# A change to a kernel

A Trainium2 kernel in raw Bass. Each change is traced through the code before it is run; then its result is given, and at the end why.

## The inputs

From the reference program:

~~~python
D_MODEL = 2048
BATCH = 1
SEQ = 512
DEPTH = 2
N_MIXERS = 2
ROPE_THETA = 500000.0
NORM_EPS = 1e-6
BLOCK = 128
POS_OFFSET_MAX = 1024
NEG_INF = -1e30
MLA_HEADS = 16
MLA_Q_RANK = 512
MLA_KV_RANK = 512
MLA_NOPE = 128
MLA_ROPE = 64
MLA_V = 128
MLA_WIDTH = MLA_HEADS * MLA_V
MLA_IN = MLA_Q_RANK + MLA_KV_RANK + MLA_ROPE + MLA_WIDTH
SWA_Q_HEADS = 32
SWA_KV_HEADS = 4
SWA_GROUP = SWA_Q_HEADS // SWA_KV_HEADS
SWA_HEAD_DIM = 64
SWA_WINDOW = 128
SWA_ROPE_DIM = SWA_HEAD_DIM // 4
SWA_WIDTH = SWA_Q_HEADS * SWA_HEAD_DIM
SWA_KV_WIDTH = SWA_KV_HEADS * SWA_HEAD_DIM
SWA_IN = SWA_WIDTH + 2 * SWA_KV_WIDTH + SWA_WIDTH
N_MLA = (DEPTH + 1) // 2
N_SWA = DEPTH // 2
DEPTH_2 = 1
CHUNK = 64
D_MIX = D_MODEL
SB_WIDTH = D_MIX // 2
LRU_WIDTH = D_MIX - SB_WIDTH
SB_HEAD_DIM = 128
SB_HEADS = SB_WIDTH // SB_HEAD_DIM
LRU_BLOCKS = 8
LRU_BLOCK_DIM = LRU_WIDTH // LRU_BLOCKS
CONV_WIDTH = 4
LRU_C = 8.0
Q_BLOCK = 128
EPS = 1e-6
D_IN = 4 * SB_WIDTH + 2 * LRU_WIDTH
def setup_inputs(seed=0):
    out = dict(first_inputs(seed))
    for name, value in second_inputs(seed + 1).items():
        if name != "x":
            out[name + "_2"] = value
    return out
def setup_inputs(seed=0):
    import zlib
    import numpy as np
    out = dict(_drawn_inputs(seed))
    spreads = {}
    factors = {'layer_norm': 3.785,
     'mla_q_norm': 8.0,
     'mla_kv_norm': 7.579,
     'swa_sinks': 6.419,
     'norm_gain_2': 5.326,
     'q_norm_gain_2': 8.0,
     'k_norm_gain_2': 8.0,
     'conv_b_2': 9.647,
     'lru_b_a_2': 64.0,
     'lru_b_x_2': 64.0}
    for name, (base, spread) in spreads.items():
        noise = np.random.default_rng([zlib.crc32(name.encode()), seed]).standard_normal(out[name].shape)
        drawn = base * np.exp(spread * noise) if base else spread * noise
        out[name] = __import__('jax').numpy.asarray(drawn.astype(out[name].dtype))
    for name, factor in factors.items():
        out[name] = (out[name] * factor).astype(out[name].dtype)
    return out
~~~

## The kernel

This version passes the check below. Parts that the changes do not touch are left out, as marked.

~~~python
from contextlib import ExitStack
import numpy as np
import concourse.bass as bass
from concourse import mybir
from concourse.alu_op_type import AluOpType as ALU
F32 = mybir.dt.float32
F32R = mybir.dt.float32r
I32 = mybir.dt.int32
ACT = mybir.ActivationFunctionType
AX = mybir.AxisListType
P = 128
S = 512
D = 2048
KC = D // P
NB = S // P
# ... lines 16 to 35 left out
GATHER = 2 * 7 * P
# ... lines 37 to 40 left out
PHASES = {"load": (1, 0, 0), "in": (1, 1, 9), "mla": (H1 + 1, H1, 2), "out1": (KC // 2 - 1, KC // 2, 2),
          "angles2": (1, 0, 0), "norm2": (1, 0, 0), "kv": (1, 1, 4), "swa": (PAIRS + 1, PAIRS, 2),
# ... lines 43 to 47 left out
    at = 0
# ... lines 49 to 62 left out
BEFORE = {1: ("mla", H1, 0), 2: ("swa", PAIRS, 1), 3: ("stick", H3, 5)}
# ... lines 64 to 68 left out
STEPS = {
    "load": {
        "A": ("hi0 hi1 hi2 hi3 hi4 hi5 hi6 hi7 hi8 hi9 hi10 hi11 hi12 hi13 hi14 hi15 sq0 sq1 sq2 sq3 sq4 sq5 sq6 "
              "sq7 sq8 sq9 sq10 sq11 sq12 sq13 sq14 sq15").split(),
        "V": ("zeros lo0 lo1 lo2 lo3 lo4 lo5 lo6 lo7 lo8 lo9 lo10 lo11 lo12 lo13 lo14 lo15 pos sum1 sum2 sum3 sum4 "
              "sum5 sum6 sum7 sum8 sum9 sum10 sum11 sum12 sum13 sum14 sum15").split(),
        "G": "zero".split(),
    },
    "in": {
        "T": "norm norms fold norm_tok".split(),
        "A": ("root hi0 sq0 hi1 sq1 hi2 sq2 table rope_sin hi3 sq3 hi4 sq4 rope_cos hi5 sq5 hi6 sq6 hi7 sq7 k_low "
              "kt_hi root_kv kr_hi root_tok").split(),
        "V": ("rstd ev0 lo0 z1 z2 ev1 lo1 a00 a01 a02 a03 a04 a05 a06 a07 r0 ev2 lo2 ev3 lo3 scaled ev4 lo4 ev5 lo5 "
              "ev6 lo6 ev7 lo7 k_sum0 k_sum1 ev8 kt_lo rkv kr_lo rstd_tok scale").split(),
        "G": "sum0 sum1 sum2 sum3 sum4 sum5 sum6 sum7".split(),
    },
    "mla": {
        "T": "s3 s2 s1 s0 t3 t2 t1 t0 values pv".split(),
        "A": "exp3 exp2 exp1 exp0 pt_hi3 pt_hi2 pt_hi1 pt_hi0 tanh turned_hi0 turned_hi1 qa_hi qb_hi v_hi0 v_hi1 v_hi2 v_hi3 kn_hi qn_hi".split(),
        "V": ("mask3 top3 minus3 mask2 top2 mask1 top1 mask0 top0 minus inv3 norm3 inv0 norm2 norm1 norm0 turned pt_lo3 "
              "pt_lo2 pt_lo1 pt_lo0 gate v_lo0 v_lo1 v_lo2 v_lo3 q_cos q_sin0 q_sin1 q_sin2 q_sin3 qr kn_ev qa_lo "
              "qb_lo kn_lo qn_lo y silu").split(),
        "G": "turned_lo0 turned_lo1".split(),
    },
    "out1": {
        "A": "sq0 sq1".split(),
        "V": "x0 x1".split(),
        "G": "sum0 sum1".split(),
    },
    "angles2": {
        "B": "cos sin".split(),
        "W": "pos sinks a00 a01 a02 a03 a04 a05 a06 a07 r0 a10 a11 a12 a13 a14 a15 a16 a17 r1".split(),
    },
    "norm2": {
        "A": "hi0 hi1 hi2 hi3 hi4 hi5 hi6 hi7 hi8 hi9 hi10 hi11 sq0 hi12 hi13 hi14 hi15 sq1".split(),
        "V": "lo0 lo1 lo2 lo3 lo4 lo5 lo6 lo7 lo8 lo9 lo10 lo11 x0 x1 lo12 lo13 lo14 lo15".split(),
        "G": "sum0 sum1".split(),
    },
    "kv": {
        "T": "norm dup0 dup1 dup2 dup3 rstd_tok v0 v1".split(),
        "A": "root dup k_hi0 k_hi1 kd_hi0 kd_hi1 kd_hi2 kd_hi3 v_hi0 v_hi1".split(),
        "V": ("rstd ev0 k_lo0 ev1 k_lo1 ev2 k_sin0 k_cos0 kr0 kd_lo0 k_sin1 k_cos1 kr1 kd_lo1 k_sin2 k_cos2 kr2 "
              "kd_lo2 k_sin3 k_cos3 kr3 kd_lo3 ev3 scale v_lo0 v_lo1").split(),
    },
    "swa": {
        "T": "s00 s01 s10 s11 pv_prev0 pv_prev1 t00 t01 t10 t11 pv0 pv1".split(),
        "A": ("exp00 exp01 exp02 exp03 sink0 exp10 exp11 exp12 exp13 sink1 norm0 norm1 tanh low_prev0 low_prev1 pt_hi00 "
              "pt_hi01 pt_hi10 pt_hi11 q_hi0 q_hi1 turned_hi y_low0 y_low1").split(),
# ... lines 117 to 123 stand in the diff
        "V": "x0 x1".split(),
        "G": "sum0 sum_f0 sum1 sum_f1".split(),
    },
    "norm3": {
        "T": "norm norm_b".split(),
        "A": ("hi0 hi1 hi2 hi3 hi4 hi5 hi6 hi7 hi8 hi9 hi10 hi11 sq0 sq_f0 hi12 hi13 hi14 hi15 sq1 sq_f1 root "
              "root_b ones abs exp").split(),
        "V": ("gains lo0 lo1 lo2 lo3 lo4 lo5 lo6 lo7 lo8 lo9 lo10 lo11 x0 x1 lo12 lo13 lo14 lo15 rstd mean_a mean_b "
              "rstd_a rstd_b rate0 rate1 rate2 rate3 rate4 rate5 rate6 rate7 rate8 rate9 rate10 rate11 rate12 "
              "rate13 rate14 rate15 rate16 rate17 rate18 rate19 rate20 rate21 rate22").split(),
        "G": "sum0 sum_f0 sum1 sum_f1".split(),
    },
    "stick": {
        "T": "z3 z2 z1 z0 t3 t2 t1 t0 lru pv q_norm k_norm vt".split(),
        "A": ("tanh_s abs3 exp3 abs2 exp2 abs1 exp1 abs0 exp0 ln3 ln2 ln1 ln0 weights3 tanh_e weights2 pt_hi3_e "
              "pt_hi2_e weights1 weights0 xc_hi w_hi pt_hi3 pt_hi2 pt_hi1 pt_hi0 tanh_l turned_hi tanh_r tanh_i q_sq q_sq_hi "
              "a tanh_a m q_root q_hi k_sq k_sq_hi k_root k_hi v_hi").split(),
        "V": ("gate silu_s sp3 seen3 after3 log_w3 masked3 sp2 seen2 after2 log_w2 masked2 sp1 seen1 after1 log_w1 "
              "masked1 sp0 seen0 after0 log_w0 masked0 pt_lo3_e pt_lo2_e xl_ev conv0 conv1 conv2 conv3 turned xc_lo w_lo "
              "pt_lo3 pt_lo2 pt_lo1 pt_lo0 silu_e gl_ev silu_l turned_lo log_a q_ev y q_sq_lo a2 m2 ix u h y_lru q_rms qn "
              "k_ev q_lo k_sq_lo v_ev k_rms kn k_lo v_lo").split(),
    },
    "out3": {
        "V": "old0 x0 old1 x1".split(),
    },
}
ENGINES = "TAVGBW"
class Steps:
    def __init__(self, table):
        self.table = table
        self.base = {}
        total = {e: 0 for e in ENGINES}
        for phase, (bodies, _, _) in PHASES.items():
            for e in ENGINES:
                self.base[phase, e] = total[e]
                total[e] += bodies * len(table.get(phase, {}).get(e, []))
    def value(self, phase, step, body):
        engine, name = step.split(".")
        names = self.table[phase][engine]
        return self.base[phase, engine] + body * len(names) + names.index(name) + 1
class Program:
    def __init__(self, eng, me, sems, steps):
        self.eng, self.me, self.sems, self.steps = eng, me, sems, steps
        self.names, self.count, self.skipped, self.name = [], 0, 0, None
    def body(self, phase, i):
# ... lines 169 to 171 left out
        assert isinstance(i, int) or not self.skipped or not self.names, (phase, self.me)
    def at(self, step, body=None, phase=None):
        return (self.sems[step[0]],
                self.steps.value(phase or self.name, step, self.i if body is None else body))
# ... lines 176 to 182 left out
def lin(const, per, i):
    return const + i * per if per and not (isinstance(i, int) and i == 0) else const
def first_pieces(phases):
    at, found = 0, []
# ... lines 187 to 192 left out
class Tile:
    def __init__(self, phase, i, k=0, odd=None):
        at = 0
# ... lines 196 to 199 left out
        self.phase, self.i, self.k = phase, i, k
        self.per, self.at = PHASES[phase][2], at + k
# ... lines 202 to 204 left out
        self.static_first = self.per == 0 or isinstance(i, int) and i == 0
        self.odd = i % 2 == 1 if isinstance(i, int) else odd
# ... lines 207 to 211 left out
    def order(self, p):
        if self.phase in OUTPUTS and not (isinstance(self.i, int) and self.i == 0) or self.at < 2:
# ... lines 214 to 219 left out
    def piece_slot(self, p):
        n = self.base() + self.order(p) + (0 if self.phase in OUTPUTS and isinstance(self.i, int) and self.i == 0
# ... lines 222 to 233 left out
    def raw_free(self):
        natural = 2 * PIECES - 1 if self.at == 2 else PIECES * (self.at - 1)
        if self.phase in OUTPUTS and isinstance(self.i, int) and self.i == 1:
            return self.base() + PIECES * (self.k + 1)
        if self.phase in OUTPUTS and not (isinstance(self.i, int) and self.i == 0):
            return lin(self.base() + 2 * PIECES - 1 + self.k - SPLIT, PIECES * self.per, self.i)
        if self.phase in ("kv", "stick") and self.k == 0 and (self.per == 0 or isinstance(self.i, int) and self.i == 0):
# ... lines 241 to 280 left out
def build(nc, x, positions, sinks, params, consts, w, out):
# ... lines 282 to 285 left out
    with ExitStack() as ctx:
        def sb(name, shape, dt=F32, scope=ctx):
            return scope.enter_context(nc.sbuf_tensor(name, shape, dt))
        turned, gathered = sb("turned", [P, GATHER]), sb("gathered", [P, GATHER])
# ... lines 290 to 335 left out
        with ExitStack() as scope:
# ... lines 337 to 340 left out
            pair = sb("pair", [P, NB, 2, HD2], F32R, scope)
# ... lines 342 to 346 left out
            s_pT_hi, s_pT_lo = sb("s_pT_hi", [P, 2 * 7 * P], F32R, scope), sb("s_pT_lo", [P, 2 * 7 * P], F32R, scope)
# ... lines 348 to 415 left out
        def weight_dmas(tile):
# ... lines 417 to 430 left out
            name, col = {
# ... lines 432 to 435 left out
                "swa": ("swa_w_in", (i * P if k == 0 else C_GATE2 + i * P)),
# ... lines 437 to 463 left out
        def split(buf, tile, p):
            n = 2 * V1 if tile.phase == "mla" and tile.k == 1 and tile.odd and p in VALUES else P
            return buf[:, tile.piece_slot(p), :].rearrange("p (c n) -> p c n", n=n)
# ... lines 467 to 496 left out
        def multiply(q, tile, p, psum, a_hi, a_lo, chunk, start, stop, before=lambda chunk: None,
                     chunks=range(PIECE // P), counted=1):
# ... lines 499 to 509 left out
        def multiply_tile(q, tile, psum, before=lambda chunk: None):
# ... lines 511 to 514 left out
        def copy_hi(q, out, in_, step, scale=1.0, rest=False):
            q.eng.activation(out, in_, ACT.Copy if isinstance(scale, float) else ACT.Identity,
                             scale=scale).then_inc(*q.did(step, rest))
        def sub_lo(q, out, in_, hi_part, step):
            q.eng.tensor_tensor(out, in_, hi_part.bitcast(F32), ALU.subtract).then_inc(*q.did(step))
# ... lines 520 to 523 left out
        def loop(eng, a, b, step=1):
# ... lines 525 to 534 left out
        def sync_program(eng):
            q = Program(eng, "S", sems, steps)
# ... lines 537 to 547 left out
            for k in range(2, 9):
                load_tile(eng, Tile("in", 0, k))
            attention_dmas(q, "mla", 1)
            output_dmas(q, 1, "kv")
            q.body("norm2", 0)
            spill(q, 1)
            for k in range(2, 4):
                load_tile(eng, Tile("kv", 0, k))
            eng.wait_ge(s_spill, 64)
            q.eng.wait_ge(*q.at(f"A.hi{KC - 1}"))
            q.eng.wait_ge(*q.at(f"V.lo{KC - 1}"))
            eng.dma_start(s_con[:, :], consts[:, NCON:NCON + NSCON]).then_inc(s_scon, 16)
            attention_dmas(q, "swa", 2)
            output_dmas(q, 2, "stick")
            q.body("norm3", 0)
            spill(q, 2)
            eng.wait_ge(s_spill, 128)
            q.eng.wait_ge(*q.at(f"A.hi{KC - 1}"))
            q.eng.wait_ge(*q.at(f"V.lo{KC - 1}"))
            eng.dma_start(d_con[:, :], consts[:, CONST["strict"].start:CONST["strict01"].stop]).then_inc(s_dcon, 16)
            stick_dmas(q)
            output_dmas(q, 3, None)
        def spill(q, n):
            for part in range(4):
                if part == 3:
                    q.eng.wait_ge(*q.at("V.x1", phase=f"norm{n + 1}", body=0))
                else:
                    q.eng.wait_ge(*q.at("V.x1", phase=f"out{n}", body=2 * part + 1))
                q.eng.dma_start(x_dram[4 * part:4 * part + 4].rearrange("c p s -> p c s"),
                                xT[:, 4 * part:4 * part + 4, :]).then_inc(s_spill, 16)
        def store_y(q, phase, body, tile_at):
            q.eng.wait_ge(*q.at("V.y" if phase == "mla" else "V.y_prev", body=body, phase=phase))
            q.eng.dma_start(y_dram[tile_at], (y_out if phase == "mla" else s_y)[:, 0, :]).then_inc(s_ystore, 16)
        def load_y(q, n, part):
            attention, units, last = BEFORE[n]
            stores = sum(BEFORE[m][1] - 1 for m in range(1, n)) + (4 * part + 4 if n < 3 and part < 3 else units - 1)
            q.eng.wait_ge(s_ystore, 16 + 16 * stores)
            q.eng.wait_ge(s_used, Tile(attention, units - 1, last).used(part))
            chunks = slice(4 * part, min(4 * part + 4, KC - 2 if n == 2 else KC - 1))
            q.eng.dma_start(y_whole[:, chunks, :], y_dram[chunks].rearrange("c p s -> p c s")).then_inc(s_yload[part], 16)
        def attention_dmas(q, phase, n):
            units, tiles = PHASES[phase][1:]
            def gather(i):
                q.eng.wait_ge(*q.at("V.turned", body=i, phase=phase))
# ... lines 592 to 597 stand in the diff
                    load_tile(q.eng, Tile(phase, i, k, odd))
                    if k == 0 and turned:
                        gather(i - 1)
                if store:
                    store_y(q, phase, i - 1, i - (2 if phase == "mla" else 3))
            unit(0, False, turned=False)
            unit(1, False, turned=False)
            if phase == "mla":
                with loop(q.eng, 2, units - 1, 2) as i:
                    unit(i, True, False)
                    unit(i + 1, True, True)
            else:
                unit(2, False)
                with loop(q.eng, 3, units) as i:
                    unit(i, True)
            load_tile(q.eng, Tile(f"out{n}", 0, 0))
            gather(units - 1)
            if phase == "mla":
                load_tile(q.eng, Tile(f"out{n}", 0, 1))
                for part in range(3):
                    load_y(q, n, part)
                store_y(q, phase, units - 1, units - 2)
            else:
                store_y(q, phase, units - 1, units - 3)
                q.eng.sem_inc(s_ystore, 16)
                load_y(q, n, 2)
            if n == 1:
                q.eng.wait_ge(*q.at("V.qn_lo", body=units - 1, phase=phase))
                q.eng.dma_start(s_pos_i, positions.to_broadcast([P, S])).then_inc(s_pos, 16)
                q.eng.wait_ge(*q.at("T.s0", body=units, phase=phase))
                q.eng.dma_start(s_sinks[:, 0, :], sinks.to_broadcast([P, H2])).then_inc(s_pos, 16)
        def stick_dmas(q):
            units = PHASES["stick"][1]
            def lru_weights(i):
                if not (isinstance(i, int) and i == 0):
                    q.eng.wait_ge(*q.at("V.w_lo", body=i - 1, phase="stick"))
                for n, name in enumerate(("lru_w_a_2", "lru_w_x_2")):
                    q.eng.dma_start(d_w[:, n, :], w[name][bass.ds(i, 1)].rearrange("o i j -> (o i) j")).then_inc(s_lru, 16)
            def store(i, attention, lru):
                if attention:
                    q.eng.wait_ge(*q.at("V.y", body=i, phase="stick"))
                    q.eng.dma_start(y_dram[i - 1 + H3], d_y[:, 0, :]).then_inc(s_ystore, 16)
                if lru:
                    q.eng.wait_ge(*q.at("V.y_lru", body=i, phase="stick"))
                    q.eng.dma_start(y_dram[i], d_y[:, 1, :]).then_inc(s_ylru, 16)
            def unit(i, attention, lru):
                first = isinstance(i, int) and i == 0
# ... lines 645 to 666 left out
        def output_dmas(q, n, after):
# ... lines 668 to 679 left out
            def unit(i):
                for k in range(2):
                    load_tile(q.eng, Tile(phase, i, k))
                if isinstance(i, int) and i == 2:
# ... lines 684 to 702 left out
        def load_A(q):
# ... lines 704 to 710 left out
            q.eng.wait_ge(*q.at("G.zero"))
# ... lines 712 to 786 left out
        def sum_G(q, j, first, into, source):
            q.eng.wait_ge(*q.at(source))
            s = square[:, j % 2, :]
            if not first:
                q.eng.wait_ge(*q.at(f"G.sum{j - 1}"))
# ... lines 792 to 797 left out
        def in_T(q):
# ... lines 799 to 825 left out
            q.eng.wait_ge(*q.at(f"G.sum{KROPE - 1}"))
# ... lines 827 to 838 left out
        def in_A(q):
# ... lines 840 to 843 left out
            for k in range(KROPE + 1):
# ... lines 845 to 855 left out
                if k < KROPE:
                    copy_hi(q, c_hi[:, k, :], c_raw[:, k % 2, :], f"hi{k}", g("gq", k) if k < RC else g("gkv", k - RC))
                    if k >= 2:
                        q.eng.wait_ge(*q.at(f"G.sum{k - 2}"))
# ... lines 860 to 877 left out
        def in_V(q):
# ... lines 879 to 918 left out
            sub_lo(q, kt_lo[:, :], k_sum[:, :], kt_hi[:, :], "kt_lo")
# ... lines 920 to 924 left out
            sub_lo(q, kr_lo[:, :], pt[1][:, :], kr_hi[:, :], "kr_lo")
# ... lines 926 to 929 left out
        def in_G(q):
            q.body("in", 0)
            q.eng.wait_ge(*q.at("T.norm"))
            for k in range(KROPE):
                into = acc_q[:, :] if k < RC else acc_kv
                if k == RC:
                    q.eng.wait_ge(*q.at(f"G.sum{k - 1}"))
# ... lines 937 to 957 left out
        def gather_dmas(q, run, bands):
            for half in range(2):
                for a in (2 * half, 2 * half + 1):
                    for k in bands:
                        q.eng.dma_start(gathered[k * Q32:(k + 1) * Q32, a * run:(a + 1) * run],
# ... lines 963 to 976 left out
        def mla_T(q, i, proj, attn, odd):
# ... lines 978 to 998 left out
            if isinstance(i, int) and i == 1:
# ... lines 1000 to 1004 left out
            if attn:
# ... lines 1006 to 1016 left out
                if not (isinstance(i, int) and i == 1):
# ... lines 1018 to 1053 left out
            if attn:
                if odd:
                    q.eng.wait_ge(*q.at("V.v_lo3"))
                q.eng.wait_ge(*q.at("G.turned_lo1" if proj else "V.pt_lo0"))
                if not isinstance(i, int) or i >= 2:
# ... lines 1059 to 1074 left out
        def mla_A(q, i, proj, attn, nxt, odd):
# ... lines 1076 to 1100 left out
            def turned_hi(b):
# ... lines 1102 to 1105 left out
            turned_hi(3)
# ... lines 1107 to 1112 left out
            turned_hi(2)
            turned_hi(1)
            turned_hi(0)
# ... lines 1116 to 1121 left out
            if proj and attn:
                for half in range(2):
                    q.eng.wait_ge(s_turned[half], lin(0, 8 * QUADS * QUADS, i))
                    copy_hi(q, half_of(pT_hi, half), half_of(gathered, half), f"turned_hi{half}")
# ... lines 1126 to 1142 left out
        def mla_G(q, i, proj, attn, odd):
            q.body("mla", i)
            if proj and attn:
                for half in range(2):
                    q.eng.wait_ge(*q.at(f"A.turned_hi{half}"))
                    sub_lo(q, half_of(pT_lo, half), half_of(gathered, half), half_of(pT_hi, half), f"turned_lo{half}")
        def mla_V(q, i, proj, attn, nxt, odd):
# ... lines 1150 to 1189 left out
            def turned_lo(b):
                if not proj:
                    q.eng.wait_ge(*q.at(f"A.pt_hi{b if b > 1 else 0}"))
                    sub_lo(q, query_block(pT_lo, b), PT_BANK[b][:, 0:(b + 1) * P].rearrange("p (j n) -> p j n", n=P),
# ... lines 1194 to 1224 left out
            if proj:
# ... lines 1226 to 1229 left out
                if not odd:
                    q.eng.wait_ge(*q.at("A.qa_hi"))
                    sub_lo(q, q_stack_a[ROPE1:P, :], qr[0:ROPE1, :], q_stack_a[0:ROPE1, :], "qa_lo")
                    q.eng.wait_ge(*q.at("A.qb_hi"))
                    sub_lo(q, q_stack_b[0:ROPE1, :], qr[ROPE1:P, :], q_stack_b[ROPE1:P, :], "qb_lo")
                q.eng.wait_ge(*q.at("A.kn_hi"))
                sub_lo(q, kn_lo[:, :], kn, kn_hi[:, :], "kn_lo")
                q.eng.wait_ge(*q.at("A.qn_hi"))
                sub_lo(q, qn_lo[:, :], (pp[0] if odd else ps[1])[:, :], qn_hi[:, :], "qn_lo")
            if attn:
                q.eng.wait_ge(*q.at("T.pv"))
                if proj and (not isinstance(i, int) or i >= 2):
# ... lines 1242 to 1251 left out
        def pipelined(q, body, phase, after, lookahead=True):
# ... lines 1253 to 1281 left out
        def y_hi(q, n, chunks):
            for j in chunks:
# ... lines 1284 to 1286 left out
                elif n == 2 and j == KC - 2:
                    q.eng.wait_ge(*q.at("V.y_prev", phase="swa", body=PAIRS))
# ... lines 1289 to 1320 left out
        def output_bank(i, k):
            return ps[2 * k] if isinstance(i, int) and i == 1 else pp[k]
        def by_turns(q, phase, i, before, a=0):
            for m in range(a, 2 * PIECES):
                p, k = divmod(m, 2)
                if p == 0 and not (isinstance(i, int) and i == 1):
# ... lines 1327 to 1343 left out
        def x_new(i):
            return d_y if isinstance(i, int) and i == 1 else square
        def output_A(q, n):
            phase, units = f"out{n}", PHASES[f"out{n}"][1]
            def unit(i):
                q.body(phase, i)
                for m in range(1 if n == LAYERS and isinstance(i, int) and i == 0 else 0, 2 * PIECES):
# ... lines 1351 to 1364 left out
        def squares_A(q, n, i, k):
            last = not isinstance(i, int) or i < LAST
            src = xT[:, bass.ds(i * 2 + k, 1), :].rearrange("p o s -> p (o s)")
            q.eng.wait_ge(*q.at(f"V.x{k}"))
            if not (isinstance(i, int) and i == 0):
                step = f"G.sum{'_f' * (n == 2)}{k}"
# ... lines 1371 to 1375 left out
        def output_V(q, n):
            phase, units = f"out{n}", PHASES[f"out{n}"][1]
            def unit(i):
                q.body(phase, i)
                first, last = (isinstance(i, int) and i == m for m in (0, units - 1))
# ... lines 1381 to 1404 left out
        def x_V(q, n, i, k):
            if isinstance(i, int) and i == 0 and k == 0:
# ... lines 1407 to 1413 left out
            if n == LAYERS and not (isinstance(i, int) and i < 2):
# ... lines 1415 to 1425 left out
        def squares_G(q, n, i):
            last = not isinstance(i, int) or i < LAST
            for k in range(2):
                for f, into, src in (("", acc[:, :], square), ("_f", acc_b, square_f))[:n]:
                    q.eng.wait_ge(*q.at(f"A.sq{f}{k}"))
                    if isinstance(i, int) and i == 0 and k == 0:
                        q.eng.tensor_copy(into, src[:, k, :]).then_inc(*q.did(f"sum{f}0"))
                    else:
                        if k:
                            q.eng.wait_ge(*q.at(f"G.sum{f}0"))
                        else:
                            q.eng.wait_ge(*(q.at(f"G.sum{f}1", i - 1) if last else q.at(f"G.sum{f}1", LAST - 1, f"out{n}")))
# ... lines 1438 to 1490 left out
        def kv_T(q):
            q.body("kv", 0)
            q.eng.wait_ge(*q.at("V.x0", phase="norm2", body=0))
            for p in range(PIECES):
                multiply(q, Tile("kv", 0, 0), p, pp[0], act_hi, act_lo, 4 * p, p == 0, p == PIECES - 1,
                         lambda ch: q.eng.wait_ge(*q.at(f"V.lo{ch}", phase="norm2", body=0)))
                if p == 1:
                    q.eng.wait_ge(*q.at("G.sum1", phase="norm2", body=0))
# ... lines 1499 to 1503 left out
            for n, (t_, v) in enumerate(DUP):
# ... lines 1505 to 1507 left out
                for m, psum in enumerate(pt):
                    d = s_dup[:, (2 * m + v) * P:(2 * m + v + 1) * P]
                    q.eng.matmul(psum[:, :], d, s_q_a[:, :] if t_ == 0 else s_pT_hi[:, 0:S], start=True, stop=False)
                    last = q.eng.matmul(psum[:, :], d, s_q_b[:, :] if t_ == 0 else s_pT_lo[:, 0:S], start=False, stop=True)
# ... lines 1512 to 1519 left out
            for t_ in range(2):
                if t_ == 1:
                    for p in range(2):
                        multiply(q, Tile("swa", 0, 0), p, pp[0], act_hi, act_lo, 4 * p, p == 0, False)
# ... lines 1524 to 1528 left out
        def kv_A(q):
# ... lines 1530 to 1543 left out
            copy_hi(q, s_pT_hi[:, 0:S], s_prob[:, 0, 0:S], "k_hi1")
# ... lines 1545 to 1547 left out
            for p in range(PIECES):
                hi(q, Tile("swa", 0, 0), p)
# ... lines 1550 to 1552 left out
        def kv_V(q):
# ... lines 1554 to 1564 left out
            sub_lo(q, s_q_b[:, :], s_q[:, :], s_q_a[:, :], "k_lo0")
# ... lines 1566 to 1568 left out
            sub_lo(q, s_pT_lo[:, 0:S], s_prob[:, 0, 0:S], s_pT_hi[:, 0:S], "k_lo1")
# ... lines 1570 to 1574 left out
            for n in range(4):
# ... lines 1576 to 1587 left out
                sub_lo(q, s_k_lo[:, n, :], dst, s_k_hi[:, n, :], f"kd_lo{n}")
            for p in range(PIECES):
                lo(q, Tile("swa", 0, 0), p)
# ... lines 1591 to 1595 left out
            for t_ in range(2):
                q.eng.wait_ge(*q.at(f"A.v_hi{t_}"))
                cols = slice(t_ * P, (t_ + 1) * P)
                sub_lo(q, s_v_lo[:, :, cols], ps[t_][:, :].rearrange("p (b n) -> p b n", n=P), s_v_hi[:, :, cols], f"v_lo{t_}")
# ... lines 1600 to 1605 left out
        def turn_pair(q, h):
            rows = turned[:, :].rearrange("p (g n) -> p g n", g=QUADS)
            for block, slot, n in ((0, 0, 1), (2, 1, 6)):
                at = (7 * h + slot) * Q32
                out_ = rows[:, :, at:at + n * Q32].rearrange("p g (b n) -> p b g n", n=Q32)
                in_ = s_prob[:, h, block * P:(block + n) * P].rearrange("p (b g n) -> p b g n", g=QUADS, n=Q32)
                m = q.eng.transpose(out_, in_)
            return m
        def pair_slots(pT, at, n):
            return pT[:, :].rearrange("p (a h n) -> p a h n", a=QUADS, h=2)[:, :, :, at * Q32:(at + n) * Q32]
        def pair_tokens(bank, to, n):
            return bank.rearrange("p (a h n) -> p a h n", a=QUADS, h=2)[:, :, :, to * Q32:(to + n) * Q32]
        def head_tokens(bank, h):
            return bank.rearrange("p (a h b n) -> p h b a n", a=QUADS, h=2, b=2)[:, h]
        def turned_blocks(pT, h, half):
            return pT[:, (7 * h + 4 * half) * P:(7 * h + (4, 7)[half]) * P]
        PARTNER = [n + ROPE2 // 2 if n < ROPE2 // 2 else n - ROPE2 // 2 if n < ROPE2 else n for n in range(32)]
        def swa_T(q, i, proj, attn):
            q.body("swa", i)
            q_tile, gate_tile = Tile("swa", i, 0), Tile("swa", i, 1)
            def piece(tile, p, psum):
                if proj:
                    multiply(q, tile, p, psum, act_hi, act_lo, 4 * p, p == 0, p == PIECES - 1)
            def scores(h, half):
                if attn:
                    for b in (2 * half, 2 * half + 1):
                        t_, k_ = slice(b * P, (b + 1) * P), max(b - 1, 0) * P
                        o = BANKS[h][half][:, b % 2 * 2 * P:(b % 2 + 1) * 2 * P]
                        q.eng.matmul(o, (s_q_a, s_q_b)[h][:, t_], pairk_hi[:, k_:k_ + 2 * P], start=True, stop=False)
                        m = q.eng.matmul(o, (s_q_a, s_q_b)[h][:, t_], pairk_lo[:, k_:k_ + 2 * P], start=False, stop=True)
                    m.then_inc(*q.did(f"s{h}{half}", rest=h == 1 and half == 1 and isinstance(i, int) and i == 1))
            def turn(h):
                if not proj:
                    if h == 0:
                        q.eng.wait_ge(*q.at("V.y_prev"))
                    q.eng.wait_ge(*q.at(f"A.norm{h}"))
                    for slot, b, k_ in ((0, 0, 0), (1, 1, 0), (2, 1, 1), (3, 2, 1)):
                        n = (b * 2 + (k_ - max(b - 1, 0))) * P
                        m = q.eng.transpose(TURNED[h][0][:, slot * P:(slot + 1) * P], s_prob[:, h, n:n + P], c("ident"))
                    m.then_inc(*q.did(f"t{h}0"))
                    for slot, b, k_ in ((1, 3, 3), (2, 2, 2), (3, 3, 2)):
                        n = (b * 2 + (k_ - (b - 1))) * P
                        m = q.eng.transpose(TURNED[h][1][:, slot * P:(slot + 1) * P], s_prob[:, h, n:n + P], c("ident"))
                    m.then_inc(*q.did(f"t{h}1"))
# ... lines 1650 to 1656 stand in the diff
                    for n, (j, at, to, blocks) in enumerate(parts):
                        both = pair[:, j, :, :].rearrange("p d n -> p (d n)")
                        q.eng.matmul(pair_tokens(bank[:, :], to, blocks), both, pair_slots(s_pT_hi, at, blocks),
                                     start=n == 0, stop=False, skip_group_check=True)
                        m = q.eng.matmul(pair_tokens(bank[0:HD2, :], to, blocks), pair[:, j, 0, :], pair_slots(s_pT_lo, at, blocks),
                                         start=False, stop=n == len(parts) - 1, skip_group_check=True)
                    m.then_inc(*q.did(f"pv_prev{half}", rest=half == 1 and proj))
            def pv():
                if not proj:
                    q.eng.wait_ge(*q.at("V.pt_lo11"))
                    q.eng.wait_ge(*q.at("G.pair", i))
                    hi_, lo_ = (pT[:, :].rearrange("p (h n) -> p h n", h=2) for pT in (s_pT_hi, s_pT_lo))
                    for half, parts in enumerate((((0, 0, 0, 2), (1, 2, 1, 1)), ((2, 5, 0, 2), (1, 3, 0, 1), (3, 4, 1, 1)))):
                        bank = SUM_BANK[half][:, :].rearrange("p (h n) -> p h n", h=2)
                        for n, (j, at, to, blocks) in enumerate(parts):
                            from_, t_ = slice(at * P, (at + blocks) * P), slice(to * P, (to + blocks) * P)
                            both = pair[:, j, :, :].rearrange("p d n -> p (d n)")
                            q.eng.matmul(bank[:, :, t_], both, hi_[:, :, from_], start=n == 0, stop=False, skip_group_check=True)
                            m = q.eng.matmul(bank[0:HD2, :, t_], pair[:, j, 0, :], lo_[:, :, from_], start=False,
                                             stop=n == len(parts) - 1, skip_group_check=True)
                        m.then_inc(*q.did(f"pv{half}", rest=half == 1 and not proj))
            if attn:
                q.eng.wait_ge(*q.at("V.q_lo1", i - 1))
                q.eng.wait_ge(*q.at("G.keys", i - 1))
            scores(0, 0)
            scores(0, 1)
            scores(1, 0)
            scores(1, 1)
            if attn:
                piece(q_tile, 0, pp[0])
                piece(q_tile, 1, pp[0])
            piece(q_tile, 2, pp[0])
            if not proj:
                early_output(q, 2, 0, 1)
                q.eng.wait_ge(*q.at("V.gate"))
                early_output(q, 2, 1, 3)
            piece(q_tile, 3, pp[0])
            pv_prev()
            if not proj:
                early_output(q, 2, 3, 4)
                early_output(q, 2, 4, 5, range(0, 2))
            turn(0)
            if not proj:
                early_output(q, 2, 4, 5, range(2, 4))
# ... lines 1701 to 1717 left out
        def swa_A(q, i, proj, attn, nxt):
            q.body("swa", i)
            ends = nxt and nxt.phase == "out2"
            def this_hi(p):
                if proj:
                    hi(q, Tile("swa", i, 1), p)
# ... lines 1724 to 1734 left out
            def sink(h):
                if attn:
                    q.eng.activation(s_sinkexp[:, h, :], s_minus[:, h, :], ACT.Exp, bias=s_sink[:, 0, h:h + 1]).then_inc(*q.did(f"sink{h}"))
# ... lines 1738 to 1748 left out
            def low_prev(half):
                if attn and (not isinstance(i, int) or i >= 2):
                    q.eng.wait_ge(*q.at(f"T.pv_prev{half}"))
                    q.eng.activation(s_y_low[0:HD2, half, :], PAIR_BANK[half][HD2:P, :], ACT.Copy).then_inc(*q.did(f"low_prev{half}"))
            def gathered_hi():
                if attn and proj:
                    for half in range(2):
                        q.eng.wait_ge(s_turned[half], lin(8 * QUADS * QUADS * (H1 - 1), 8 * QUADS * QUADS, i))
                    copy_hi(q, s_pT_hi[:, :], gathered[:, :], "turned_hi", rest=True)
            def turned_hi(h, half):
                if not proj:
                    q.eng.wait_ge(*q.at(f"T.t{h}{half}"))
                    copy_hi(q, turned_blocks(s_pT_hi, h, half), TURNED[h][half][:, half * P:], f"pt_hi{h}{half}")
            weights(0, 0)
            weights(0, 1)
            sink(0)
# ... lines 1765 to 1768 left out
            sink(1)
# ... lines 1770 to 1786 left out
            turned_hi(0, 0)
            turned_hi(0, 1)
            turned_hi(1, 0)
            turned_hi(1, 1)
# ... lines 1791 to 1812 left out
        def swa_V(q, i, proj, attn, nxt):
            q.body("swa", i)
            q_tile, gate_tile = Tile("swa", i, 0), Tile("swa", i, 1)
# ... lines 1816 to 1821 left out
            def maxima(h, half):
                if attn:
                    if half == 0:
                        q.eng.wait_ge(*q.at(f"T.s{h}1"))
                        if h == 0:
                            q.eng.wait_ge(*q.at("G.sink", i))
                        q.eng.wait_ge(*q.at(("V.gate", "V.minus01")[h]))
                        q.eng.sem_inc(*q.did(f"ready{h}"))
                    for b in (2 * half, 2 * half + 1):
                        scores = BANKS[h][half][:, b % 2 * 2 * P:(b % 2 + 1) * 2 * P]
                        m = q.eng.tensor_tensor_reduce(scores, scores, sc("band")[:, b * 2 * P - half * 2 * P:(b + 1) * 2 * P - half * 2 * P],
                                                       s_q_scale[:, b:b + 1], s_sink[:, 1, h:h + 1], ALU.add, ALU.min,
                                                       s_minus[:, h, b:b + 1])
                    m.then_inc(*q.did(f"minus{h}{half}"))
            def inverse(h):
                if attn:
                    q.eng.wait_ge(*q.at(f"A.sink{h}"))
                    q.eng.tensor_tensor(s_total[:, h, :], s_total[:, h, :], s_sinkexp[:, h, :], ALU.add).then_inc(*q.did(f"sum{h}"))
                    q.eng.wait_ge(*q.at(f"V.sum{h}"))
                    q.eng.reciprocal(s_inv[:, h, :], s_total[:, h, :]).then_inc(*q.did(f"inv{h}"))
            def turned_lo(h, half):
                if not proj:
                    q.eng.wait_ge(*q.at(f"A.pt_hi{h}{half}"))
                    sub_lo(q, turned_blocks(s_pT_lo, h, half), TURNED[h][half][:, half * P:], turned_blocks(s_pT_hi, h, half),
                           f"pt_lo{h}{half}")
            def first_lo(p):
                if not proj:
                    lo(q, Tile("out2", 0, 1), p)
            if not proj:
                y_lo(q, 2, range(0, 2))
            if attn:
                multiplied(q, Tile("swa", i - 1, 1))
                if not isinstance(i, int) or i >= 2:
                    q.eng.wait_ge(*q.at("V.silu", i - 1))
                q.eng.tensor_tensor(s_gate, pp[1][:, :], rstd[:, :], ALU.mult).then_inc(*q.did("gate"))
            if not proj:
                y_lo(q, 2, range(2, 4))
            first_lo(0)
            def sum_prev(half):
                q.eng.wait_ge(*q.at(f"A.low_prev{half}"))
                for h in range(2):
                    to = s_y_sum[h * HD2:(h + 1) * HD2, half * 2 * P:(half + 1) * 2 * P]
                    q.eng.tensor_tensor(to.rearrange("p (b a n) -> p b a n", b=2, a=QUADS), head_tokens(PAIR_BANK[half][0:HD2, :], h),
                                        head_tokens(s_y_low[0:HD2, half, :], h), ALU.add).then_inc(*q.did(f"sum_prev{half}{h}"))
            prev = attn and (not isinstance(i, int) or i >= 2)
            maxima(0, 0)
            maxima(0, 1)
# ... lines 1869 to 1875 stand in the diff
            first_lo(1)
            if not proj:
                y_lo(q, 2, range(8, 12))
            first_lo(2)
            if attn and proj:
                for h in range(2):
                    q.eng.wait_ge(*q.at(f"A.norm{h}"))
                    m = turn_pair(q, h)
                    if h == 0:
                        this_lo(0)
                m.then_inc(*q.did("turned"))
            else:
                this_lo(0)
            this_lo(1)
            if proj:
                multiplied(q, q_tile)
                if attn:
                    q.eng.wait_ge(*q.at("V.q_lo1", i - 1))
                q.eng.tensor_tensor(s_q[:, :], pp[0][:, :], s_cos[:, :], ALU.mult).then_inc(*q.did("q_cos"))
                q.eng.stream_shuffle(s_spin, pp[0][:, :], PARTNER).then_inc(*q.did("q_turn"))
                q.eng.wait_ge(*q.at("V.q_turn"))
                q.eng.tensor_tensor(s_spin, s_spin, s_sin[:, :], ALU.mult).then_inc(*q.did("q_sin"))
                q.eng.wait_ge(*q.at("V.q_sin"))
                q.eng.tensor_tensor(s_q[:, :], s_q[:, :], s_spin, ALU.add).then_inc(*q.did("qr"))
            this_lo(2)
            if proj:
                q.eng.wait_ge(*q.at("A.q_hi0"))
                sub_lo(q, s_q_a[HD2:P, :], s_q[0:HD2, :], s_q_a[0:HD2, :], "q_lo0")
                q.eng.wait_ge(*q.at("A.q_hi1"))
                q.eng.tensor_tensor(s_q_b[0:HD2, :], s_q[HD2:P, :], s_q_b[HD2:P, :].bitcast(F32),
                                    ALU.subtract).then_inc(*q.did("q_lo1", rest=not attn))
            this_lo(3)
            if prev:
                sum_prev(0)
                sum_prev(1)
                if proj:
                    q.eng.wait_ge(s_ystore, lin(16 * (H1 - 2), 16, i))
                q.eng.wait_ge(*q.at("V.sum_prev11"))
                q.eng.scalar_tensor_tensor(s_y[:, 0, :] if proj else y_whole[:, KC - 2, :], s_y_sum[:, :], 0.5, s_y[:, 1, :],
                                           ALU.mult, ALU.mult).then_inc(*q.did("y_prev"))
                q.eng.wait_ge(*q.at("V.y_prev"))
            if attn:
                q.eng.wait_ge(*q.at("A.tanh"))
                q.eng.scalar_tensor_tensor(s_y[:, 1, :], s_th[:, :], 1.0, s_gate, ALU.add,
                                           ALU.mult).then_inc(*q.did("silu", rest=proj))
            if not proj:
                y_lo(q, 2, range(12, KC - 1))
            turned_lo(0, 0)
            turned_lo(0, 1)
            first_lo(3)
            turned_lo(1, 0)
            turned_lo(1, 1)
            def sum_rows(half):
                if not proj:
                    q.eng.wait_ge(*q.at(f"A.y_low{half}"))
                    for h in range(2):
                        from_ = slice(h * 2 * P, (h + 1) * 2 * P)
                        q.eng.tensor_tensor(s_y_sum[h * HD2:(h + 1) * HD2, half * 2 * P:(half + 1) * 2 * P],
                                            SUM_BANK[half][0:HD2, from_], s_y_low[0:HD2, half, from_],
                                            ALU.add).then_inc(*q.did(f"y_sum{half}{h}"))
            sum_rows(0)
            sum_rows(1)
            if not proj:
                q.eng.wait_ge(*q.at("V.y_sum11"))
                q.eng.scalar_tensor_tensor(last_y, s_y_sum[:, :], 0.5, s_y[:, 1, :], ALU.mult, ALU.mult).then_inc(*q.did("y"))
            next_lo(0)
            next_lo(1)
            next_lo(2)
            next_lo(3)
        def swa_G(q, i, proj, attn):
            q.body("swa", i)
            prev = attn and not (isinstance(i, int) and i == 1)
            if attn:
# ... lines 1949 to 1954 stand in the diff
                else:
                    q.eng.wait_ge(*q.at("V.v_lo1", phase="kv", body=0))
                for dst, src in ((pairk_hi, s_k_hi), (pairk_lo, s_k_lo)):
                    m = q.eng.tensor_copy(dst[:, :], src[:, bass.ds(i // PAIRS_PER_KV, 1), :].bitcast(F32).rearrange("p o s -> p (o s)"))
                m.then_inc(*q.did("keys"))
            if not proj:
                y_lo(q, 2, Y_GPSIMD[2])
            if attn:
                if prev:
                    q.eng.wait_ge(*q.at("T.pv_prev1"))
                for place, src in ((0, s_v_hi), (1, s_v_lo)):
                    m = q.eng.tensor_copy(pair[:, :, place, :], src[:, :, bass.ds((i - 1) // PAIRS_PER_KV * HD2, HD2)].bitcast(F32))
                m.then_inc(*q.did("pair"))
        def norm3_T(q):
            q.body("norm3", 0)
            last_unit_T(q, 2)
            for p in range(PIECES):
                multiply(q, Tile("stick", 0, XL), p, ps[2], act_hi, act_lo, 4 * p, p == 0, p == PIECES - 1,
                         lambda ch: q.eng.wait_ge(*q.at(f"V.lo{ch}")))
                if p == 2:
                    q.eng.wait_ge(*q.at("G.sum_f1"))
                    q.eng.matmul(ps[0][:, :], c("ones"), acc[:, :], start=True, stop=True).then_inc(*q.did("norm"))
                    q.eng.matmul(ps[1][:, :], c("ones"), acc_b, start=True, stop=True).then_inc(*q.did("norm_b"))
            q.eng.wait_ge(*q.at("V.x1"))
            multiply_tile(q, Tile("stick", 0, GL), pp[1])
        def norm3_A(q):
            q.body("norm3", 0)
            q.eng.wait_ge(*q.at("V.gains"))
            last_unit_A(q, 2, Tile("stick", 0, XL))
            for p in range(PIECES):
                hi(q, Tile("stick", 0, GL), p)
            rms_A(q, ps[0], D, "T.norm", "root", root[:, :])
            for p in range(PIECES):
                hi(q, Tile("stick", 0, Q3), p)
            q.eng.wait_ge(*q.at("V.mean_b"))
            q.eng.activation(root[:, :], rstd[:, :], ACT.Sqrt, bias=c("eps", 0), scale=1.0 / D).then_inc(*q.did("root_b"))
            copy_hi(q, d_ones[:, :], c("ones"), "ones")
            lam = par[:, PARAM["lam"]]
            q.eng.activation(d_t[:, :], lam, ACT.Abs).then_inc(*q.did("abs"))
            q.eng.wait_ge(*q.at("A.abs"))
            q.eng.activation(d_t[:, :], d_t[:, :], ACT.Exp, scale=-1.0).then_inc(*q.did("exp"))
        def norm3_V(q):
            q.body("norm3", 0)
            q.eng.tensor_tensor(gains[:, :], par[:, PARAM["gf"]], par[:, PARAM["g3"]], ALU.mult).then_inc(*q.did("gains"))
# ... lines 1999 to 2047 left out
        def stick_T(q, i, proj, attn):
# ... lines 2049 to 2104 left out
            if attn:
                q.eng.wait_ge(*q.at("V.turned_lo" if proj else "V.pt_lo0"))
                if not isinstance(i, int) or i >= 2:
# ... lines 2108 to 2143 left out
        def stick_A(q, i, proj, attn, nxt):
# ... lines 2145 to 2150 left out
            def turned_hi(b, step=None):
# ... lines 2152 to 2193 left out
            if attn:
# ... lines 2195 to 2197 left out
                else:
                    for b in reversed(range(NB)):
# ... lines 2200 to 2204 left out
                        if b == 2:
                            turned_hi(3, "pt_hi3_e")
                            turned_hi(2, "pt_hi2_e")
# ... lines 2208 to 2217 left out
            turned_hi(1)
            turned_hi(0)
# ... lines 2220 to 2223 left out
            if proj:
                q.eng.wait_ge(*q.at("V.gl_ev"))
                q.eng.activation(d_thl[:, :], d_gl[:, :], ACT.Tanh, scale=0.5).then_inc(*q.did("tanh_l"))
                if attn:
                    for half in range(2):
                        q.eng.wait_ge(s_turned[half], lin(8 * QUADS * QUADS * (H1 + PAIRS - 2), 8 * QUADS * QUADS, i))
                    copy_hi(q, d_pT_hi[:, 0:QUADS * SLOTS], gathered[:, 0:QUADS * SLOTS], "turned_hi", scale=0.5)
# ... lines 2231 to 2269 left out
        def stick_V(q, i, proj, attn, nxt):
# ... lines 2271 to 2278 left out
            def turned_lo(b):
                if not proj:
                    moved = "_e" if b > 1 and not proj else ""
                    q.eng.wait_ge(*q.at(f"A.pt_hi{b if b > 1 else 0}{moved}"))
                    sub_lo(q, query_block(d_pT_lo, b), turned_bank(b, proj)[:, 0:(b + 1) * P].rearrange("p (j n) -> p j n", n=P),
                           query_block(d_pT_hi, b), f"pt_lo{b}{moved}")
            def silu_s(step, tanh):
                q.eng.wait_ge(*q.at(tanh))
                if not isinstance(i, int) or i >= 2:
# ... lines 2288 to 2298 left out
            if attn:
# ... lines 2300 to 2302 left out
                if isinstance(i, int) and i == 1:
# ... lines 2304 to 2350 left out
            if proj:
                q.eng.wait_ge(*q.at("A.xc_hi"))
                sub_lo(q, d_xc_lo[:, :], d_xc[:, :], d_xc_hi[:, :], "xc_lo")
                q.eng.wait_ge(*q.at("A.w_hi"))
                sub_lo(q, d_w_lo[:, :, :], d_w[:, :, :], d_w_hi[:, :, :], "w_lo")
# ... lines 2356 to 2371 left out
            if proj and attn:
                q.eng.wait_ge(*q.at("A.turned_hi"))
                all_ = slice(0, QUADS * SLOTS)
                q.eng.scalar_tensor_tensor(d_pT_lo[:, all_], gathered[:, all_], 0.5, d_pT_hi[:, all_].bitcast(F32),
# ... lines 2376 to 2393 left out
            if proj:
                q.eng.wait_ge(*q.at("A.q_sq_hi"))
                sub_lo(q, d_q_lo[:, :], d_sq, d_q_hi[:, :], "q_sq_lo")
# ... lines 2397 to 2414 left out
            if proj:
# ... lines 2416 to 2423 left out
                sub_lo(q, d_q_lo[:, :], d_q[:, :], d_q_hi[:, :], "q_lo")
            lo_(GS, 0, 1)
            if proj:
                q.eng.wait_ge(*q.at("A.k_sq_hi"))
                sub_lo(q, d_k_lo[:, :], d_sq, d_k_hi[:, :], "k_sq_lo")
# ... lines 2429 to 2433 left out
            if proj:
# ... lines 2435 to 2439 left out
                sub_lo(q, d_k_lo[:, :], d_k[:, :], d_k_hi[:, :], "k_lo")
                q.eng.wait_ge(*q.at("A.v_hi"))
                sub_lo(q, d_v_lo[:, :], pt[0][:, :], d_v_hi[:, :], "v_lo")
# ... lines 2443 to 2447 left out
        def _(eng):
# ... lines 2449 to 2454 left out
            pipelined(q, swa_T, "swa", None, lookahead=False)
# ... lines 2456 to 2460 left out
        def _(eng):
            q = Program(eng, "A", sems, steps)
# ... lines 2463 to 2469 left out
            pipelined(q, swa_A, "swa", Tile("out2", 0, 0))
# ... lines 2471 to 2477 left out
        def _(eng):
            q = Program(eng, "V", sems, steps)
# ... lines 2480 to 2486 left out
            pipelined(q, swa_V, "swa", Tile("out2", 0, 0))
# ... lines 2488 to 2494 left out
        def _(eng):
            q = Program(eng, "G", sems, steps)
# ... lines 2497 to 2541 left out
~~~

## The check

Each version is built for the chip and then run in the instruction-level simulator with its race detector on. The run must end, and the outputs must be finite and agree with the reference within bounds. A version can fail by a data race, a semaphore race, a deadlock, NaN or inf, wrong values, a read of memory that it has not written, or a refusal by the build. The simulator fills memory that was never written with NaN and refuses most reads of bytes that still belong to an earlier tile.

## Change 1, to the kernel above

~~~diff
--- before.py
+++ after.py
@@ -117,7 +117,7 @@
         "V": ("gate ready0 minus00 minus01 ready1 minus10 minus11 sum0 inv0 lo_prev sum1 inv1 turned q_cos q_turn q_sin qr "
               "q_lo0 q_lo1 sum_prev00 sum_prev01 sum_prev10 sum_prev11 y_prev silu pt_lo00 pt_lo01 pt_lo10 pt_lo11 "
               "y_sum00 y_sum01 y_sum10 y_sum11 y").split(),
-        "G": "sink keys pair".split(),
+        "G": "sink low_parts keys pair".split(),
     },
     "out2": {
         "A": "sq0 sq_f0 sq1 sq_f1".split(),
@@ -592,6 +592,8 @@
                 if phase == "mla":
                     gather_dmas(q, SLOTS, SYNC_BANDS)
                 else:
+                    if not (isinstance(i, int) and i == 1):
+                        q.eng.wait_ge(*q.at("G.low_parts", body=i, phase="swa"))
                     gather_dmas(q, PAIR_SLOTS, range(QUADS))
             def unit(i, store, odd=None, turned=True):
                 for k in range(tiles):
@@ -1650,7 +1652,7 @@
             def pv_prev():
                 if not attn or (isinstance(i, int) and i == 1):
                     return
-                q.eng.wait_ge(*q.at("V.lo_prev"))
+                q.eng.wait_ge(*q.at("G.low_parts" if proj else "V.lo_prev"))
                 q.eng.wait_ge(*q.at("G.pair", i - 1))
                 for half, parts in enumerate((((0, 0, 0, 2), (1, 2, 1, 1)), ((2, 4, 0, 2), (1, 3, 0, 1), (3, 6, 1, 1)))):
                     bank = PAIR_BANK[half]
@@ -1869,7 +1871,7 @@
             maxima(1, 0)
             maxima(1, 1)
             inverse(0)
-            if prev:
+            if not proj:
                 q.eng.wait_ge(*q.at("A.turned_hi", i - 1))
                 sub_lo(q, s_pT_lo[:, :], gathered[:, :], s_pT_hi[:, :], "lo_prev")
             inverse(1)
@@ -1949,6 +1951,9 @@
                 if prev:
                     q.eng.wait_ge(*q.at("A.sink1", i - 1))
                 q.eng.tensor_copy(s_sink[:, :, :], s_sinks[:, :, bass.ds((i - 1) * 2, 2)]).then_inc(*q.did("sink"))
+            if prev and proj:
+                q.eng.wait_ge(*q.at("A.turned_hi", i - 1))
+                sub_lo(q, s_pT_lo[:, :], gathered[:, :], s_pT_hi[:, :], "low_parts")
             if proj:
                 if attn:
                     q.eng.wait_ge(*q.at("T.s11"))
~~~

### Trace

1. The hunks in order.
 - STEPS: the swa list of G becomes `sink low_parts keys pair`, four values per body. V keeps `lo_prev`.
 - `gather`: for swa, the S queue also waits for G.low_parts(i) unless i is the int 1. Buffer: `gathered`.
 - `pv_prev`: T waits for G.low_parts when `proj`, else for V.lo_prev.
 - `swa_V`: `lo_prev` is done only when `not proj`.
 - `swa_G`: for `prev and proj`, wait A.turned_hi(i-1), then `s_pT_lo = gathered - s_pT_hi`, between sink and keys.

2. Counting on G. Body 0 does keys only, so sink and low_parts are skipped before it and pair after it. Body 1 does sink, keys, pair. Bodies 2 to 15 do all four. Body 16 does sink and pair. Can `did` skip inside a body? Its lines are left out, but A already skips `pt_hi00..pt_hi11` between `low_prev1` and `q_hi0` in loop bodies, and G skipped keys in body 16. Body 1 ends with pair, so nothing is pending at a loop start at 2. On V, `sum1` now carries the skipped `lo_prev` in projecting bodies, which is the same mid-body skip.

3. S queue trips. unit(2) calls gather(1) with no new wait, and body 1 has no low_parts. The loop from 3 calls gather(2) to gather(14), then gather(15) follows as an int. Bodies 2 to 15 all have `proj`, so each awaited increment is a real instruction.

4. Overwrite of `gathered`. gather(i) replaces data that A.turned_hi(i-1) and G.low_parts(i) read. The wait on G.low_parts(i) covers the G read, and low_parts itself waited for A.turned_hi(i-1). gather(15) is last read by V.lo_prev(16), after A.turned_hi(15). Closed.

5. Data for low_parts(2). A.turned_hi(1) waits for `s_turned` at 128*(H1-1)+128, which is the H1-1 mla gathers plus gather(1), all bytes landed. `gathered` then holds gather(1) and `s_pT_hi` its high part. Right generation.

6. Overwrite of `s_pT_lo`. T.pv_prev(i-1) reads it. A.low_prev(i-1) waits for T.pv_prev0 and 1, and A.turned_hi comes later in A's table, so G's wait implies the reads are done. For i=2 the older readers are the kv matmuls; A.turned_hi(1) sits behind A's body-1 weights, which need T's later scores. V.lo_prev(16) waits for A.turned_hi(15), behind pv_prev(15), which waited for G.low_parts(15). Closed.

7. Overwrite of `s_pT_hi`. A.turned_hi(i) follows T.pv_prev(i), which waited for G.low_parts(i). The new G reader is finished.

8. V lost its wait on A.turned_hi(i-1). Does `turn_pair` overwrite `turned` while gather(i-1) reads? `inverse(0)` waits for A.sink0(i), a higher value of the same A count than turned_hi(i-1), and turned_hi waited for both `s_turned`. The Trainium skill (TensorE page) states that ACT and DVE are strict FIFO. Closed by `q.eng.wait_ge(*q.at(f"A.sink{h}"))`.

9. T lost its wait on V.lo_prev(i), which also implied V.gate(i) and V.sum_prev11(i-1). Does pv_prev(i) overwrite PAIR_BANK under `sum_prev`? T issues q_tile pieces 0 to 3 first; their low parts come from V's `next_lo(0..3)` in body i-1, after sum_prev. The wait inside `multiply` is left out, but those bytes have no other printed producer. A's reader is covered by turned_hi(i-1).

10. Does PAIR_BANK share a bank with BANKS, whose exp reads the old wait covered for head 0? `scores(0, 0)` of body i starts after only V.q_lo1(i-1) and G.keys(i-1), before sum_prev(i-1) is known finished. Such sharing would make the passing version race on every trip, so the banks are disjoint.

11. Does the gate projection overwrite pp[1] before V.gate(i)? Lines 1701 to 1717 are left out. The gate tile's low parts come from V `this_lo(0..3)` in the same body, after gate. Body 1 never had the lo_prev wait, so this order existed without it.

12. Cycles. low_parts(i) needs A.turned_hi(i-1), gather(i-1), V.turned(i-1) and low_parts(i-1), all older. G.sink(i), needed by V's maxima, precedes it; T.s11(i), needed by keys, needs only keys(i-1). T.pv_prev(i) needs pair(i-1), which precedes low_parts(i). No cycle.

13. Legality. All three operands are SBUF, so GpSimd's lack of PSUM access does not matter. `mla_G` uses the same `sub_lo` form with SBUF operands, and the fp32 subtraction is unchanged. Each core handles its own partitions, and no following G instruction reads s_pT_lo.

14. No fault was found. The riskiest access is pv_prev's write to PAIR_BANK without the V wait, closed by the q_tile pieces' need of V's `next_lo`. The remaining doubt is in the unseen `multiply` and `did` lines. The forecast is a pass.

Verdict before the run: it passes the check (chance of passing: 88 in 100).

### Result

The version passed the check. It also gave the right result on a Trainium2 chip.

## Why change 1 passed

A near version failed with a data race:

~~~text
RaceCondition: Single-core race (core 0)
WRITE(gathered) without proper synchronization with prior op READ(gathered) which is Pool instruction #77, but this WRITE is only synchronized with Pool instructions through #76. The current op is SDMA packets on HWDGE queue of SP (qSPDynamicHW) engines 0,1,2,3,4,5,6,7,8,9,10,11,12,13,14,15 (#278 on engine 0).
Prior Instruction I-10543 :  PL TensorTensor wait:S[scalar_steps]>=R[Pool_tmp_10540] out=[dt.float32r@s_pT_lo_set:[[1792, 128], [1, 1792]]] in=[dt.float32@gathered_set:[[1792, 128], [1, 1792]], dt.float32@s_pT_hi_set:[[1792, 128], [1, 1792]]] op=AluOpType.subtract  update:S[gpsimd_steps]++1
[cut]
~~~

From that version to this one:

~~~diff
--- before.py
+++ after.py
@@ -593,4 +593,6 @@
                     gather_dmas(q, SLOTS, SYNC_BANDS)
                 else:
+                    if not (isinstance(i, int) and i == 1):
+                        q.eng.wait_ge(*q.at("G.low_parts", body=i, phase="swa"))
                     gather_dmas(q, PAIR_SLOTS, range(QUADS))
             def unit(i, store, odd=None, turned=True):
~~~

The change moves the read of `gathered` in bodies 2 to 15 from the V queue to Pool. Before, `gather` was covered by `V.turned`: V's `lo_prev` increment stands earlier in the same count, so reaching `V.turned` for body i also meant that body's read of `gathered` was complete.

After the move, `V.turned` no longer counts that read. V still waits for `G.sink` through `maxima`, but `sink` stands just before `low_parts` on Pool. The near version's message fits this: its DMA write of `gathered` is ordered "through #76", while the subtraction into `s_pT_lo` is Pool #77. That #76 is the `sink` copy is likely, since the message does not name it.

The differing lines are the guard and `q.eng.wait_ge(*q.at("G.low_parts", body=i, phase="swa"))`. They make SP wait for the subtraction's own completion increment before it issues the next gather. Body 1 has no `low_parts`, so gather(1) is exempt; the int 15 and the loop's bodies 2 to 14 all have one. Body 16 reads on V as before.

The rule comes from the message and the code: when another engine reads the buffer, an overwriting DMA must be issued behind a wait that covers that read, on a count that includes the last reader or on one reached only after a wait or an explicit drain that covers it. The other side is closed by `G.low_parts` in `pv_prev` and by `A.turned_hi` before the subtraction.

The trace in hindsight. The forecast was right. Steps 3 and 4 decided it: they match gathers 2 to 15 to real `low_parts` increments and place the Pool read before the overwrite. The near run shows that this wait is needed.

Step 12 is false in "needs only keys(i-1)": before `scores`, T also waits for `q.at("V.q_lo1", i - 1)`. That is an older body too, so no cycle follows.

Step 14 ranked the write to PAIR_BANK as the riskiest access; the near run failed at `gathered`, already closed in step 4. Steps 2, 9, 10 and 11 leaned on left-out lines of `did`, `multiply`, the bank assignments and the gate tile's code. The pass settles those doubts for this version in the simulator; the chip run gave right values, without proving each ordering.

To carry over. When a read of a buffer refilled by DMA moves to another engine, check that the refill waits on a count that includes the moved read, or on one reached only after a wait or an explicit drain that covers it; the old engine's later step or the new engine's step just before it is not enough by itself.
